# A change to a kernel

A Trainium2 kernel in Tile for eight cores. Each change is traced through the code before it is run; then its result is given, and at the end why.

## The inputs

From the reference program:

~~~python
D_MODEL = 2048
BATCH = 1
SEQ = 256
DEPTH = 1
RWKV_WIDTH = 1024
RWKV_HEAD_DIM = 64
RWKV_HEADS = RWKV_WIDTH // RWKV_HEAD_DIM
DECAY_LORA = 64
ICLR_LORA = 64
GN_EPS = 64e-5
MOBA_WIDTH = 1024
MOBA_HEAD_DIM = 64
MOBA_HEADS = MOBA_WIDTH // MOBA_HEAD_DIM
MOBA_BLOCK = 256
MOBA_TOPK = 3
QUERY_CHUNK = 16
RMS_EPS = 1e-6
NEG_INF = -1e30
IN_SPLITS = (RWKV_WIDTH, RWKV_WIDTH, RWKV_WIDTH, RWKV_WIDTH, DECAY_LORA, ICLR_LORA,
             MOBA_WIDTH, MOBA_WIDTH, MOBA_WIDTH, MOBA_WIDTH, D_MODEL, D_MODEL)
IN_COLS = 4 * RWKV_WIDTH + DECAY_LORA + ICLR_LORA + 4 * MOBA_WIDTH + 2 * D_MODEL
kernel_name = "hybrid_rwkv7_moba_gated_block"
_first_inputs = setup_float32
_narrow_inputs = setup_float32
~~~

## The kernel

This version passes the check below. Lines that stand in the diff are not repeated here, as marked.

~~~python
import numpy as np
import ml_dtypes
import concourse.bass as bass
import concourse.tile as tile
from concourse import mybir
# ... lines 6 to 11 stand in the diff
T = 256
KT = 16
CDEC = float(np.exp(-0.5))
def input_shard_spec():
    spec = {}
    for n in ("mu_r", "mu_k", "mu_v", "w0", "a0", "k_k", "k_a", "r_k", "gn_w", "gn_b"):
        spec[n] = (None, ALL8)
    for n in ("w_decay_up", "w_iclr_up", "w_proj_rwkv", "w_proj_moba", "w_out"):
        spec[n] = (None, None, ALL8)
    return spec
def _consts():
# ... lines 23 to 36 stand in the diff
def kernel(tc, ins, outs):
    nc = tc.nc
    out = outs[0]
    V, S, G, P = nc.vector, nc.scalar, nc.gpsimd, nc.tensor
    pid = nc.sync.partition_id()
    x = ins["x"][0]
    win = ins["w_in"][0].rearrange("(kt p) n -> p kt n", p=128)
    cdram = nc.inline_tensor(_consts(), name="kconsts")
    with (
        tc.sbuf_pool(name="sb", bufs=1) as sb,
        tc.sbuf_pool(name="lv", bufs=3) as lv,
        tc.psum_pool(name="ps", bufs=1) as ps,
    ):
# ... lines 50 to 58 stand in the diff
        ya_all = [st([128, 8, 128], BF, f"ya_all{h}") for h in range(2)]
        m_loc = [st([128, 2, 128], BF, f"m_loc{h}") for h in range(2)]
        m_all = [st([128, 8, 2, 128], BF, f"m_all{h}") for h in range(2)]
        o_loc = [st([128, 256], BF, f"o_loc{h}") for h in range(2)]
        o_all = [st([128, 8, 256], BF, f"o_all{h}") for h in range(2)]
        shared = [yb_all, *ya_all, *m_all, *o_all]
        with tc.collective(
            replica_groups=[list(range(8))], shared_outs=[t[:] for t in shared], sems=7
        ) as cc:
            sem_of = dict(zip([id(t) for t in shared], cc.sems))
            def gather(dst, src, pat):
# ... lines 70 to 114 stand in the diff
            nc.sync.dma_start(out=w_m[:], in_=ins["w_proj_moba"][0].rearrange("(kt p) n -> p kt n", p=128))
            w_r2 = st([128, 8, 256], BF, "w_r2")
            nc.sync.dma_start(out=w_r2[:], in_=ins["w_proj_rwkv"][0].rearrange("(kt p) n -> p kt n", p=128))
            w_o = st([128, KT, 256], BF, "w_o")
# ... lines 119 to 173 stand in the diff
                    P.matmul(acc[:], lhsT=w[:, kt, c0:c0 + 128], rhs=hT[:, kt], start=kt == 0, stop=kt == KT - 1)
                return acc
            def shifted(acc, dst, omu, mu):
                S.activation(out=dst[:], in_=acc[:], func=AF.Copy, scale=omu)
                V.scalar_tensor_tensor(out=dst[:, 1:T], in0=acc[:, 0:T - 1], scalar=mu, in1=dst[:, 1:T],
# ... lines 179 to 185 stand in the diff
            ups = pc([128, T], "ups")
            P.matmul(ups[:], lhsT=wup[0:64, :], rhs=xwa[0:64, :], start=True, stop=True)
            aps_ = pc([128, T], "aps_")
            P.matmul(aps_[:], lhsT=wup[64:128, :], rhs=xwa[64:128, :], start=True, stop=True)
            tu = st([128, T], F32, "tu")
# ... lines 191 to 200 stand in the diff
                rf = cs[:, 128 * c + 64:128 * c + 65]
                V.tensor_scalar(out=refs[:, c:c + 1], in0=rf, scalar1=CDEC / 2, scalar2=None, op0=AL.mult)
                V.tensor_scalar(out=refs[:, 2 + c:3 + c], in0=rf, scalar1=-CDEC / 2, scalar2=None, op0=AL.mult)
            Ei = st([128, 2, 129], F32, "Ei")
            En = st([128, 2, 128], F32, "En")
            for c in range(2):
                S.activation(out=Ei[:, c], in_=cs[:, c * 128:c * 128 + 129], func=AF.Exp, scale=-CDEC / 2,
                             bias=refs[:, c:c + 1])
                S.activation(out=En[:, c], in_=cs[:, c * 128 + 1:c * 128 + 129], func=AF.Exp, scale=CDEC / 2,
                             bias=refs[:, 2 + c:3 + c])
# ... lines 211 to 236 stand in the diff
            V.tensor_tensor(out=k2[:], in0=kf[:], in1=kS[:], op=AL.mult)
            Kt = st([128, 2, 128], BF, "Kt")
# ... lines 239 to 320 stand in the diff
            S.copy(out=W1[:], in_=X[:, 2])
            spm = pc([128, 128], "spm")
            P.matmul(spm[:], lhsT=tok[:, 1], rhs=Vc[:, 0], start=True, stop=False)
            P.matmul(spm[:], lhsT=tok[:, 0], rhs=U[:, 0], start=False, stop=True)
# ... lines 325 to 331 stand in the diff
            V.tensor_copy(out=U[:, 1], in_=X[:, 1])
            bps = pc([128, T], "bps")
            P.matmul(bps[:], lhsT=ones_b, rhs=rk[:], start=True, stop=True)
            bon = st([128, T], F32, "bon")
            V.tensor_tensor(out=bon[:], in0=bps[:], in1=vS[:], op=AL.mult)
            acc = proj(w_za, "acc_za")
            thz = st([128, T], F32, "thz")
            S.activation(out=thz[:], in_=acc[:], func=AF.Tanh, scale=0.5)
            zs = st([128, T], F32, "zs")
            V.scalar_tensor_tensor(out=zs[:], in0=thz[:], scalar=1.0, in1=acc[:], op0=AL.add, op1=AL.mult)
            gz = st([128, T], F32, "gz")
            S.activation(out=gz[:], in_=zs[:], func=AF.Copy, scale=col["gn_w"])
            bz = st([128, T], F32, "bz")
            V.scalar_tensor_tensor(out=bz[:], in0=bon[:], scalar=col["gn_b"], in1=zs[:], op0=AL.add, op1=AL.mult)
            for c in range(2):
# ... lines 347 to 368 stand in the diff
                gather(ya_all[c], ya_loc[c], "R p f -> S p R f")
            def proj_tok(w, name):
                acc = pmm([128, 2, 128], name)
                for tt in range(2):
                    for kt in range(KT):
# ... lines 374 to 381 stand in the diff
                sq_ = st([128, 4, 64], F32, f"sq_{nm}")
# ... lines 383 to 396 stand in the diff
                else:
                    S.copy(out=o_[:], in_=tp_[:].rearrange("p a b -> p (a b)"))
                qk.append(o_)
            qn, kn = qk
            vacc = proj_tok(w_vq, "vacc")
            vB = st([128, 2, 128], BF, "vB")
            S.copy(out=vB[:], in_=vacc[:])
            acc = proj(w_zb, "acc_zb")
            thzb = st([128, T], F32, "thzb")
            S.activation(out=thzb[:], in_=acc[:], func=AF.Tanh, scale=0.5)
# ... lines 407 to 421 stand in the diff
                nm_ = st([128, 2], F32, f"nm{h}")
                V.tensor_scalar(out=nm_[:], in0=mx[:], scalar1=-0.125, scalar2=None, op0=AL.mult)
                pe = st([128, 384], BF, f"pe{h}")
                sm = st([128, 2], F32, f"sm{h}")
                S.activation(out=pe[:, 0:128], in_=sp[:, 0:128], func=AF.Exp, scale=0.125, bias=nm_[:, 0:1],
                             accum_out=sm[:, 0:1])
                S.activation(out=pe[:, 128:384], in_=sp[:, 128:384], func=AF.Exp, scale=0.125, bias=nm_[:, 1:2],
                             accum_out=sm[:, 1:2])
                rc = st([128, 2], F32, f"rc{h}")
# ... lines 431 to 439 stand in the diff
                P.matmul(oP[hs, 128:256], lhsT=vB[:, 1, hs], rhs=PTs[:, h, 2], start=False, stop=True,
                         skip_group_check=True)
            V.tensor_tensor(out=yb_loc[:], in0=oP[:], in1=zsb[:], op=AL.mult)
            gather(yb_all, yb_loc, "R p f -> S p R f")
            gt = []
            for nm, w in (("gb", w_gb), ("ga", w_ga)):
                t = st([128, 2, T], F32, f"th_{nm}")
                for cg in range(2):
                    acc = proj(w, f"acc_{nm}{cg}", cg * 128)
                    S.activation(out=t[:, cg], in_=acc[:], func=AF.Tanh, scale=0.5)
                gt.append(t)
            thb, tha = gt
            pb = pmm([128, 2, T], "pb")
            for cg in range(2):
                for r in range(8):
                    P.matmul(pb[:, cg], lhsT=w_m[:, r, cg * 128:(cg + 1) * 128], rhs=yb_all[:, r],
                             start=r == 0, stop=r == 7)
            tB = st([128, 2, T], F32, "tB")
            V.scalar_tensor_tensor(out=tB[:], in0=thb[:], scalar=1.0, in1=pb[:], op0=AL.add, op1=AL.mult)
            for c in range(2):
                cl = slice(c * 128, (c + 1) * 128)
                pa = pmm([128, 2, 128], f"pa{c}")
                for cg in range(2):
                    for r in range(8):
                        P.matmul(pa[:, cg], lhsT=w_r2[:, r, cg * 128:(cg + 1) * 128], rhs=ya_all[c][:, r],
                                 start=r == 0, stop=r == 7)
                tA = st([128, 2, 128], F32, f"tA{c}")
                V.scalar_tensor_tensor(out=tA[:], in0=tha[:, :, cl], scalar=1.0, in1=pa[:], op0=AL.add, op1=AL.mult)
                V.tensor_tensor(out=m_loc[c][:], in0=tA[:], in1=tB[:, :, cl], op=AL.add)
                gather(m_all[c], m_loc[c], "R p a f -> S p R a f")
            for c in range(2):
                po = pmm([128, 256], f"po{c}")
                for r in range(8):
                    for cg in range(2):
                        P.matmul(po[:], lhsT=m_all[c][:, r, cg], rhs=w_o[:, 2 * r + cg],
                                 start=r + cg == 0, stop=r == 7 and cg == 1)
                V.scalar_tensor_tensor(out=o_loc[c][:], in0=po[:], scalar=0.25, in1=xo[:, c], op0=AL.mult, op1=AL.add)
                gather(o_all[c], o_loc[c], "R p f -> S p R f")
                nc.sync.dma_start(out=out[0, c * 128:(c + 1) * 128, :].rearrange("p (r f) -> p r f", r=8),
                                  in_=o_all[c][:])
~~~

## The check

Each version is built for the chip and then run in the instruction-level simulator with its race detector on. The run must end, and the outputs must be finite and agree with the reference within bounds. A version can fail by a data race, a semaphore race, a deadlock, NaN or inf, wrong values, a read of memory that it has not written, or a refusal by the build. The simulator fills memory that was never written with NaN and refuses most reads of bytes that still belong to an earlier tile. Tile gives a tile its slot at its first write; tiles of one tag take their slots in the order in which the code first writes them, while other ready work may be reordered; a deadlock over slots is found when the kernel is built. The race detector takes semaphore waits and drains, with what follows from them, as order. Queue order serves between TensorE's matmuls and transposes, except in the row-tile case below; on another engine it does not order a compute instruction's write after an earlier compute instruction's read, whatever the distance. It also counts as data races, when nothing orders them, two engines on one PSUM bank and 32-partition quadrant, reads included; two matmuls from different row tiles of one tiling mode into one bank and quadrant; and two Pool instructions in which different Q7 cores both read or both write the same 16 partitions, the cores being counted from each operand's start partition. A wait on an engine's compute instruction covers its earlier compute instructions. Most reads of SBUF or PSUM bytes last written under another tensor's name are refused, padding included.

## Change 1, to the kernel above

~~~diff
--- before.py
+++ after.py
@@ -6,6 +6,7 @@
 ALL8 = ("core_a", "core_b", "hbm")
 BF = mybir.dt.bfloat16
 F32 = mybir.dt.float32
+I32 = mybir.dt.int32
 AL = mybir.AluOpType
 AF = mybir.ActivationFunctionType
 AX = mybir.AxisListType
@@ -23,14 +24,14 @@
     i = np.arange(128)
     blk = (i[:, None] // 64) == (i[None, :] // 64)
     eye = np.eye(128)
+    strict = i[:, None] < i[None, :]
     c = [
         eye,
-        -eye,
         eye - blk / 64.0,
         blk * 1.0,
-        blk / 64.0,
-        -1.0 * (i[:, None] < i[None, :]),
-        -1.0 * (i[:, None] > i[None, :]),
+        strict * 1.0,
+        strict * 1.0,
+        strict.T * 1.0,
         np.where(i[None, :] > i[:, None], -1e30, 0.0),
     ]
     return np.concatenate(c, axis=1).astype(ml_dtypes.bfloat16)
@@ -50,9 +51,11 @@
         def st(shape, dt, name):
             return sb.tile(shape, dt, name=name)
         def pmm(shape, name, dt=F32):
-            return ps.tile(shape, dt, name=name, tag="mm", bufs=3)
+            return ps.tile(shape, dt, name=name, tag="mm", bufs=2)
         def pc(shape, name, dt=F32):
-            return ps.tile(shape, dt, name=name, tag="c", bufs=4)
+            return ps.tile(shape, dt, name=name, tag="c", bufs=3)
+        def pt(shape, name, dt=F32):
+            return ps.tile(shape, dt, name=name, tag="t", bufs=2)
         yb_loc = st([128, T], BF, "yb_loc")
         yb_all = st([128, 8, T], BF, "yb_all")
         ya_loc = [st([128, 128], BF, f"ya_loc{h}") for h in range(2)]
@@ -70,45 +73,61 @@
                 sem = sem_of[id(dst)]
                 inc = cc.remote_dma_broadcast_einops(dst[:], src[:], remote_sem=sem, repeat=pat)
                 cc.wait_inc(sem, inc, acquire=[dst[:]])
+            warm = st([128, 8], F32, "warm")
+            V.memset(warm[:], 0.0)
+            zer = st([128, 384], BF, "zer")
+            V.memset(zer[:], 0.0)
+            rowsA = st([16, 128], BF, "rowsA")
+            rowsB = st([16, 128], BF, "rowsB")
+            V.memset(rowsB[:], 0.0)
             xs = st([128, 2, 2048], BF, "xs")
-            for tt in range(2):
-                for h in range(2):
-                    nc.sync.dma_start(out=xs[:, tt, h * 1024:(h + 1) * 1024],
-                                      in_=x[tt * 128:(tt + 1) * 128, h * 1024:(h + 1) * 1024])
-            cst = st([128, 8, 128], BF, "cst")
-            S.dma_start(out=cst[:, 0], in_=cdram[:, 0:128])
-            ident, negI, cent, ones_b, mean_b, mSU, mSL, causal = (cst[:, k] for k in range(8))
-            zer = st([128, 384], BF, "zer")
-            G.memset(zer[:], 0.0)
-            rows = st([32, 128], BF, "rows")
-            G.memset(rows[:], 0.0)
-            names = ["mu_r", "mu_k", "mu_v", "w0", "a0", "k_k", "k_a", "r_k", "gn_w", "gn_b"]
-            G.dma_start(out=rows[0:16, :], in_=ins["norm_w"][0].rearrange("(a b) -> a b", b=128))
-            for i, n in enumerate(names):
-                G.dma_start(out=rows[16 + i:17 + i, :], in_=ins[n][0:1, :])
-            G.dma_start(out=rows[26:27, 0:64], in_=ins["mu_w"][0:1, :])
-            G.dma_start(out=rows[26:27, 64:128], in_=ins["mu_a"][0:1, :])
-            for i, n in enumerate(("q_norm_w", "k_norm_w")):
-                for h in range(2):
-                    G.dma_start(out=rows[27 + i:28 + i, h * 64:(h + 1) * 64], in_=ins[n][0:1, :])
+            ident = st([128, 128], BF, "ident")
+            cst = st([128, 6, 128], BF, "cst")
+            cent, ones_b, causal = cst[:, 0], cst[:, 1], cst[:, 5]
+            strict2, lower = cst[:, 2:4], cst[:, 4]
+            wup = st([128, 128], BF, "wup")
+            vi = {}
+            def vrow(eng, n):
+                i = vi[n] = len(vi)
+                if n in ("q_norm_w", "k_norm_w"):
+                    eng.dma_start(out=rowsB[i:i + 1, :].rearrange("p (a b) -> p a b", a=2),
+                                  in_=ins[n][0:1, :].unsqueeze(1).broadcast_to([1, 2, 64]))
+                elif n == "mu_l":
+                    eng.dma_start(out=rowsB[i:i + 1, 0:64], in_=ins["mu_w"][0:1, :])
+                    eng.dma_start(out=rowsB[i:i + 1, 64:128], in_=ins["mu_a"][0:1, :])
+                else:
+                    eng.dma_start(out=rowsB[i:i + 1, :], in_=ins[n][0:1, :])
             def wload(name, base, width, dyn=True):
                 t = st([128, KT, width], BF, name)
                 src = win[:, :, bass.ds(pid * width + base, width)] if dyn else win[:, :, base:base + width]
                 nc.sync.dma_start(out=t[:], in_=src)
                 return t
+            S.dma_start(out=ident[:], in_=cdram[:, 0:128])
+            for tt in range(2):
+                for h in range(2):
+                    nc.sync.dma_start(out=xs[:, tt, h * 1024:(h + 1) * 1024],
+                                      in_=x[tt * 128:(tt + 1) * 128, h * 1024:(h + 1) * 1024])
+            G.dma_start(out=rowsA[:], in_=ins["norm_w"][0].rearrange("(a b) -> a b", b=128))
+            S.activation(out=warm[:], in_=warm[:], func=AF.Exp)
             w_l = wload("w_l", 4096, 128, dyn=False)
-            S.dma_start(out=cst[:, 1:8], in_=cdram[:, 128:1024].rearrange("p (a b) -> p a b", b=128))
-            wup = st([128, 128], BF, "wup")
-            S.dma_start(out=wup[0:64, :], in_=ins["w_decay_up"][0])
-            S.dma_start(out=wup[64:128, :], in_=ins["w_iclr_up"][0])
+            for n in ("w0", "a0", "mu_l", "mu_k", "k_k", "k_a"):
+                vrow(G, n)
+            S.dma_start(out=cst[:], in_=cdram[:, 128:896].rearrange("p (a b) -> p a b", b=128))
             w_k = wload("w_k", 1024, 128)
+            vrow(nc.sync, "mu_r")
+            vrow(nc.sync, "r_k")
+            vrow(nc.sync, "mu_v")
+            G.dma_start(out=wup[0:64, :], in_=ins["w_decay_up"][0])
+            G.dma_start(out=wup[64:128, :], in_=ins["w_iclr_up"][0])
             w_r = wload("w_r", 0, 128)
+            for n in ("gn_w", "gn_b", "q_norm_w", "k_norm_w"):
+                vrow(nc.sync, n)
             w_v = wload("w_v", 2048, 128)
+            w_za = wload("w_za", 3072, 128)
             w_q = wload("w_q", 4224, 128)
             w_kq = wload("w_kq", 5248, 128)
             w_vq = wload("w_vq", 6272, 128)
             w_zb = wload("w_zb", 7296, 128)
-            w_za = wload("w_za", 3072, 128)
             w_gb = wload("w_gb", 10368, 256)
             w_ga = wload("w_ga", 8320, 256)
             w_m = st([128, 8, 256], BF, "w_m")
@@ -119,55 +138,98 @@
             nc.sync.dma_start(out=w_o[:], in_=ins["w_out"][0].rearrange("(kt p) n -> p kt n", p=128))
             xo = st([128, 2, 256], BF, "xo")
             nc.sync.dma_start(out=xo[:], in_=x[:, bass.ds(pid * 256, 256)].rearrange("(tt p) f -> p tt f", p=128))
-            vps = pc([128, 32], "vps", BF)
-            P.transpose(out=vps[:], in_=rows[:], identity=ident[0:32, 0:32])
-            vec = st([128, 32], F32, "vec")
-            V.tensor_copy(out=vec[:], in_=vps[:])
-            gv = vec[:, 0:16]
-            col = {n: vec[:, 16 + i:17 + i] for i, n in enumerate(names + ["mu_l", "qn", "kn"])}
-            om = st([128, 4], F32, "om")
-            V.tensor_scalar(out=om[:, 0:3], in0=vec[:, 16:19], scalar1=-1.0, scalar2=1.0, op0=AL.mult, op1=AL.add)
-            V.tensor_scalar(out=om[:, 3:4], in0=col["mu_l"], scalar1=-1.0, scalar2=1.0, op0=AL.mult, op1=AL.add)
-            hw = st([128, 2], F32, "hw")
-            V.tensor_scalar(out=hw[:], in0=vec[:, 19:21], scalar1=0.5, scalar2=None, op0=AL.mult)
-            ka = st([128, 2], F32, "ka")
-            V.tensor_scalar(out=ka[:, 0:1], in0=col["k_a"], scalar1=0.5, scalar2=None, op0=AL.mult)
-            V.tensor_scalar(out=ka[:, 1:2], in0=col["k_a"], scalar1=-0.5, scalar2=1.0, op0=AL.mult, op1=AL.add)
-            ss = st([128, 2, 2], F32, "ss")
-            sqj = st([128, 2, 1024], BF, "sqj")
-            for h in range(2):
-                S.activation(out=sqj[:, 0], in_=xs[:, 0, h * 1024:(h + 1) * 1024], func=AF.Square,
-                             accum_out=ss[:, 0, h:h + 1])
-                V.tensor_tensor_reduce(out=sqj[:, 1], in0=xs[:, 1, h * 1024:(h + 1) * 1024],
-                                       in1=xs[:, 1, h * 1024:(h + 1) * 1024], scale=1.0, scalar=0.0,
-                                       op0=AL.mult, op1=AL.add, accum_out=ss[:, 1, h:h + 1])
+            one = st([128, T], F32, "one")
+            G.memset(one[:], 1.0)
             nhalf = st([128, 8], F32, "nhalf")
             G.memset(nhalf[:], -0.5)
-            def rsqrt(src, n, scale, eps, name):
+            M0 = [[st([128, 5, 128], BF, f"M0{c}{h}") for h in range(2)] for c in range(2)]
+            for c in range(2):
+                for h in range(2):
+                    G.memset(M0[c][h][:, 0:4], 0.0)
+            cs = st([128, T + 1], F32, "cs")
+            G.memset(cs[:, 0:1], 0.0)
+            X = ps.tile([128, 3, 2, 64], F32, name="X", tag="X", bufs=1)
+            for _ in range(16):
+                P.matmul(X[:].rearrange("p a b c -> p (a b c)"), lhsT=zer[:, 0:128], rhs=zer[:], start=True,
+                         stop=False, skip_group_check=True)
+            vpsA = pc([128, 16], "vpsA", BF)
+            P.transpose(out=vpsA[:], in_=rowsA[:], identity=ident[0:16, 0:16])
+            gv = st([128, 16], F32, "gv")
+            V.tensor_copy(out=gv[:], in_=vpsA[:])
+            ss = st([128, 2, 3], F32, "ss")
+            sqj = st([128, 2, 1024], BF, "sqj")
+            def sumsq(eng, tt, lo, hi, k):
+                sl = xs[:, tt, lo:hi]
+                if eng is S:
+                    S.activation(out=sqj[:, 0, 0:hi - lo], in_=sl, func=AF.Square, accum_out=ss[:, tt, k:k + 1])
+                else:
+                    V.tensor_tensor_reduce(out=sqj[:, 1, 0:hi - lo], in0=sl, in1=sl, scale=1.0, scalar=0.0,
+                                           op0=AL.mult, op1=AL.add, accum_out=ss[:, tt, k:k + 1])
+            def rsqrt_pool(src, n, scale, eps, name):
                 v = st([128, n], F32, f"{name}_v")
                 V.tensor_scalar(out=v[:], in0=src, scalar1=scale, scalar2=eps, op0=AL.mult, op1=AL.add)
                 r = st([128, n], F32, f"{name}_r")
                 G.tensor_tensor(out=r[:], in0=v[:], in1=nhalf[:, 0:n], op=AL.pow)
                 return r
+            def rsqrt_dve(src, n, scale, eps, name):
+                v = st([128, n], F32, f"{name}_v")
+                V.tensor_scalar(out=v[:], in0=src, scalar1=scale, scalar2=eps, op0=AL.mult, op1=AL.add)
+                r = st([128, n], F32, f"{name}_r")
+                t = st([128, n], F32, f"{name}_t")
+                V.tensor_scalar(out=r[:].bitcast(I32), in0=v[:].bitcast(I32), scalar1=-0.5, scalar2=1597463007.0,
+                                op0=AL.mult, op1=AL.add)
+                for _ in range(2):
+                    V.tensor_tensor(out=t[:], in0=r[:], in1=r[:], op=AL.mult)
+                    V.scalar_tensor_tensor(out=t[:], in0=t[:], scalar=-0.5, in1=v[:], op0=AL.mult, op1=AL.mult)
+                    V.scalar_tensor_tensor(out=r[:], in0=t[:], scalar=1.5, in1=r[:], op0=AL.add, op1=AL.mult)
+                return r
             diag = []
             for tt in range(2):
+                sumsq(S, tt, 0, 1024, 0)
+                if tt == 0:
+                    sumsq(V, tt, 1024, 2048, 1)
+                else:
+                    sumsq(V, tt, 1024, 1536, 1)
+                    sumsq(S, tt, 1536, 2048, 2)
                 s1 = st([128, 1], F32, f"s1{tt}")
-                V.tensor_tensor(out=s1[:], in0=ss[:, tt, 0:1], in1=ss[:, tt, 1:2], op=AL.add)
-                rstd = rsqrt(s1[:], 1, 1.0 / 2048, 1e-6, f"rstd{tt}")
+                V.reduce_sum(out=s1[:], in_=ss[:, tt, 0:2 + tt], axis=AX.X)
+                rstd = rsqrt_pool(s1[:], 1, 1.0 / 2048, 1e-6, f"rstd{tt}")
                 dg = st([128, 128], BF, f"dg{tt}")
-                V.tensor_scalar(out=dg[:], in0=ident, scalar1=rstd[:, 0:1], scalar2=None, op0=AL.mult)
+                V.tensor_scalar(out=dg[:], in0=ident[:], scalar1=rstd[:, 0:1], scalar2=None, op0=AL.mult)
                 diag.append(dg)
             hT = st([128, KT, T], BF, "hT")
             for q in range(8):
-                tp = pc([128, 2, T], f"tp{q}")
+                tp = (pc, pt)[q % 2]([128, 2, T], f"tp{q}")
                 for tt in range(2):
                     for j in range(2):
                         kt = q * 2 + j
                         P.matmul(tp[:, j, tt * 128:(tt + 1) * 128], lhsT=xs[:, tt, kt * 128:(kt + 1) * 128],
                                  rhs=diag[tt][:], start=True, stop=True)
-                S.activation(out=hT[:, 2 * q], in_=tp[:, 0], func=AF.Copy, scale=gv[:, 2 * q:2 * q + 1])
-                V.tensor_scalar(out=hT[:, 2 * q + 1], in0=tp[:, 1], scalar1=gv[:, 2 * q + 1:2 * q + 2], scalar2=None,
-                                op0=AL.mult)
+                if q % 2:
+                    for j in range(2):
+                        S.activation(out=hT[:, 2 * q + j], in_=tp[:, j], func=AF.Copy,
+                                     scale=gv[:, 2 * q + j:2 * q + j + 1])
+                else:
+                    V.tensor_tensor(out=hT[:, 2 * q:2 * q + 2], in0=tp[:],
+                                    in1=gv[:, 2 * q:2 * q + 2].unsqueeze(2).broadcast_to([128, 2, T]), op=AL.mult)
+            vps = pc([128, 16], "vps", BF)
+            P.transpose(out=vps[:], in_=rowsB[:], identity=ident[0:16, 0:16])
+            vec = st([128, 16], F32, "vec")
+            V.tensor_copy(out=vec[:], in_=vps[:])
+            col = {n: vec[:, i:i + 1] for n, i in vi.items()}
+            om = {}
+            for n in ("mu_l", "mu_k", "mu_r", "mu_v"):
+                om[n] = st([128, 1], F32, f"om_{n}")
+                G.tensor_scalar(out=om[n][:], in0=col[n], scalar1=-1.0, scalar2=1.0, op0=AL.mult, op1=AL.add)
+            hw = st([128, 2], F32, "hw")
+            G.tensor_scalar(out=hw[:], in0=vec[:, 0:2], scalar1=0.5, scalar2=None, op0=AL.mult)
+            ka = st([128, 2], F32, "ka")
+            G.tensor_scalar(out=ka[:, 0:1], in0=col["k_a"], scalar1=0.5, scalar2=None, op0=AL.mult)
+            G.tensor_scalar(out=ka[:, 1:2], in0=col["k_a"], scalar1=-0.5, scalar2=1.0, op0=AL.mult, op1=AL.add)
+            kkh = st([128, 1], F32, "kkh")
+            G.tensor_scalar(out=kkh[:], in0=col["k_k"], scalar1=-0.5, scalar2=None, op0=AL.mult)
+            qkw = st([128, 1], F32, "qkw")
+            G.tensor_tensor(out=qkw[:], in0=col["q_norm_w"], in1=col["k_norm_w"], op=AL.mult)
             def proj(w, name, c0=0):
                 acc = pmm([128, T], name)
                 for kt in range(KT):
@@ -179,7 +241,7 @@
                                        op0=AL.mult, op1=AL.add)
             acc = proj(w_l, "acc_l")
             xl = st([128, T], F32, "xl")
-            shifted(acc, xl, om[:, 3:4], col["mu_l"])
+            shifted(acc, xl, om["mu_l"][:], col["mu_l"])
             xwa = st([128, T], BF, "xwa")
             S.activation(out=xwa[0:64], in_=xl[0:64], func=AF.Tanh)
             V.tensor_copy(out=xwa[64:128], in_=xl[64:128])
@@ -191,10 +253,6 @@
             S.activation(out=tu[:], in_=ups[:], func=AF.Tanh, scale=0.5, bias=hw[:, 0:1])
             ta = st([128, T], F32, "ta")
             S.activation(out=ta[:], in_=aps_[:], func=AF.Tanh, scale=0.5, bias=hw[:, 1:2])
-            one = st([128, T], F32, "one")
-            G.memset(one[:], 1.0)
-            cs = st([128, T + 1], F32, "cs")
-            G.memset(cs[:, 0:1], 0.0)
             V.tensor_tensor_scan(out=cs[:, 1:T + 1], data0=one[:], data1=tu[:], initial=0.0, op0=AL.add, op1=AL.add)
             refs = st([128, 5], F32, "refs")
             for c in range(2):
@@ -211,26 +269,32 @@
             S.activation(out=refs[:, 4:5], in_=refs[:, 1:2], func=AF.Exp, scale=-1.0, bias=refs[:, 0:1])
             acc = proj(w_k, "acc_k")
             kS = st([128, T], F32, "kS")
-            shifted(acc, kS, om[:, 1:2], col["mu_k"])
+            shifted(acc, kS, om["mu_k"][:], col["mu_k"])
             ksq = st([128, T], BF, "ksq")
             S.activation(out=ksq[:], in_=kS[:], func=AF.Square, scale=col["k_k"])
-            kss = pc([128, T], "kss")
-            P.matmul(kss[:], lhsT=ones_b, rhs=ksq[:], start=True, stop=True)
-            kmx = st([128, T], F32, "kmx")
-            V.tensor_scalar(out=kmx[:], in0=kss[:], scalar1=1e-24, scalar2=None, op0=AL.max)
+            kss = pc([128, 2, 2], "kss")
+            for c in range(2):
+                P.matmul(kss[:, c], lhsT=ksq[:, c * 128:(c + 1) * 128], rhs=ones_b[:, ::64], start=True, stop=True)
+            kmx = st([128, 4], F32, "kmx")
+            V.tensor_scalar(out=kmx[:], in0=kss[:].rearrange("p a b -> p (a b)"), scalar1=1e-24, scalar2=None,
+                            op0=AL.max)
+            rec = st([128, 4, 64], BF, "rec")
             V.reciprocal(out=kmx[:], in_=kmx[:])
+            V.tensor_copy(out=rec[:], in_=kmx[:].unsqueeze(2).broadcast_to([128, 4, 64]))
+            rbc = pc([128, 2, 128], "rbc")
+            for c in range(2):
+                P.matmul(rbc[:, c], lhsT=rec[:, 2 * c:2 * c + 2].rearrange("p a b -> p (a b)"), rhs=ident[:], start=True,
+                         stop=True)
             RA = st([128, 2, 2, 128], BF, "RA")
-            V.scalar_tensor_tensor(out=RA[:, :, 1], in0=kS[:].rearrange("p (c t) -> p c t", c=2), scalar=col["k_k"],
+            V.scalar_tensor_tensor(out=RA[:, :, 0], in0=kS[:].rearrange("p (c t) -> p c t", c=2), scalar=col["k_k"],
                                    in1=Ei[:, :, 0:128], op0=AL.mult, op1=AL.mult)
-            kkh = st([128, 1], F32, "kkh")
-            V.tensor_scalar(out=kkh[:], in0=col["k_k"], scalar1=0.5, scalar2=None, op0=AL.mult)
             b2 = st([128, T], F32, "b2")
             V.scalar_tensor_tensor(out=b2[:], in0=ta[:], scalar=1.0, in1=kS[:], op0=AL.add, op1=AL.mult)
             b3 = st([128, 2, 128], F32, "b3")
             V.scalar_tensor_tensor(out=b3[:], in0=b2[:].rearrange("p (c t) -> p c t", c=2), scalar=kkh[:], in1=En[:],
                                    op0=AL.mult, op1=AL.mult)
             Bt = st([128, 2, 128], BF, "Bt")
-            V.tensor_tensor(out=Bt[:], in0=b3[:], in1=kmx[:].rearrange("p (c t) -> p c t", c=2), op=AL.mult)
+            V.tensor_tensor(out=Bt[:], in0=b3[:], in1=rbc[:], op=AL.mult)
             kf = st([128, T], F32, "kf")
             G.tensor_scalar(out=kf[:], in0=ta[:], scalar1=ka[:, 0:1], scalar2=ka[:, 1:2], op0=AL.mult, op1=AL.add)
             k2 = st([128, T], F32, "k2")
@@ -239,82 +303,74 @@
             V.tensor_tensor(out=Kt[:], in0=k2[:].rearrange("p (c t) -> p c t", c=2), in1=En[:], op=AL.mult)
             acc = proj(w_r, "acc_r")
             rS = st([128, T], F32, "rS")
-            shifted(acc, rS, om[:, 0:1], col["mu_r"])
-            V.tensor_tensor(out=RA[:, :, 0], in0=rS[:].rearrange("p (c t) -> p c t", c=2), in1=Ei[:, :, 1:129],
+            shifted(acc, rS, om["mu_r"][:], col["mu_r"])
+            V.tensor_tensor(out=RA[:, :, 1], in0=rS[:].rearrange("p (c t) -> p c t", c=2), in1=Ei[:, :, 1:129],
                             op=AL.mult)
             rk = st([128, T], BF, "rk")
             V.scalar_tensor_tensor(out=rk[:], in0=rS[:], scalar=col["r_k"], in1=k2[:], op0=AL.mult, op1=AL.mult)
             acc = proj(w_v, "acc_v")
             vS = st([128, T], BF, "vS")
-            shifted(acc, vS, om[:, 2:3], col["mu_v"])
+            shifted(acc, vS, om["mu_v"][:], col["mu_v"])
             vcp = pc([128, 2, 128], "vcp")
             for c in range(2):
                 P.matmul(vcp[:, c], lhsT=vS[:, c * 128:(c + 1) * 128], rhs=cent, start=True, stop=True)
             Vc = st([128, 2, 128], BF, "Vc")
             S.copy(out=Vc[:], in_=vcp[:])
             tkp = pc([128, 2, 128], "tkp", BF)
-            P.transpose(out=tkp[:, 0], in_=Bt[:, 0], identity=ident)
-            P.transpose(out=tkp[:, 1], in_=Kt[:, 0], identity=ident)
+            P.transpose(out=tkp[:, 0], in_=Bt[:, 0], identity=ident[:])
+            P.transpose(out=tkp[:, 1], in_=Kt[:, 0], identity=ident[:])
             tok = st([128, 2, 128], BF, "tok")
             S.copy(out=tok[:], in_=tkp[:])
-            NA = [lv.tile([128, 2, 2, 128], BF, name=f"NA0_{c}", tag=f"NA{c}") for c in range(2)]
-            MM = [[st([128, 3, 128], BF, f"MM{c}{h}") for h in range(2)] for c in range(2)]
-            aP = []
             for h in range(2):
                 hs = slice(h * 64, h * 64 + 64)
-                ap_ = pc([128, 2, 128], f"pA{h}")
+                pA = pc([128, 2, 128], f"pA{h}")
                 for c in range(2):
-                    P.matmul(ap_[:, c], lhsT=RA[hs, c, 1], rhs=Bt[hs, c], start=True, stop=True)
-                aP.append(ap_)
-            for c in range(2):
-                for h in range(2):
-                    V.tensor_tensor(out=NA[c][:, h, 1], in0=aP[h][:, c], in1=mSL, op=AL.mult)
+                    P.matmul(pA[:, c], lhsT=RA[hs, c, 0], rhs=Bt[hs, c], start=True, stop=True)
+                for c in range(2):
+                    V.copy_predicated(out=M0[c][h][:, 0], mask=lower, data=pA[:, c])
             for c in range(2):
                 for h in range(2):
                     hs = slice(h * 64, h * 64 + 64)
                     pp = pc([128, 2, 2, 128], f"pp{c}{h}")
                     P.matmul(pp[:, 0], lhsT=Bt[hs, c], rhs=RA[hs, c], start=True, stop=True)
                     P.matmul(pp[:, 1], lhsT=Kt[hs, c], rhs=RA[hs, c], start=True, stop=True)
-                    V.tensor_tensor(out=NA[c][:, h, 0], in0=pp[:, 0, 1], in1=mSU, op=AL.mult)
-                    raw = lv.tile([128, 3, 128], F32, name=f"raw{c}{h}", tag="raw")
-                    S.copy(out=raw[:, 0:2], in_=pp[:, :, 0])
-                    S.mul(out=raw[:, 2], in_=pp[:, 1, 1], mul=-1.0)
-                    G.affine_select(out=MM[c][h][:, 0:2], in_=raw[:, 0:2], pattern=[[0, 2], [1, 128]],
+                    V.copy_predicated(out=M0[c][h][:, 1:4:2], mask=strict2, data=pp[:, :, 0])
+                    raw = lv.tile([128, 2, 128], BF, name=f"raw{c}{h}", tag="raw")
+                    S.copy(out=raw[:], in_=pp[:, :, 1])
+                    G.affine_select(out=M0[c][h][:, 2:5:2], in_=raw[:], pattern=[[0, 2], [1, 128]],
                                     compare_op=AL.is_ge, fill=0.0, base=0, channel_multiplier=-1)
-                    G.affine_select(out=MM[c][h][:, 2], in_=raw[:, 2], pattern=[[1, 128]],
-                                    compare_op=AL.is_gt, fill=0.0, base=0, channel_multiplier=-1)
-            X = ps.tile([128, 3, 2, 64], F32, name="X", tag="X", bufs=1)
-            P.matmul(X[:].rearrange("p a b c -> p (a b c)"), lhsT=ident, rhs=zer[:], start=True, stop=False,
-                     skip_group_check=True)
-            P.matmul(X[:, 2], lhsT=RA[:, 1, 1], rhs=negI, start=False, stop=False, skip_group_check=True)
-            for c in range(2):
-                for h in range(2):
-                    P.matmul(X[:, c, h], lhsT=MM[c][h][:, 2], rhs=Vc[:, c, h * 64:h * 64 + 64], start=False,
+            P.matmul(X[:, 2], lhsT=RA[:, 1, 0], rhs=ident[:], start=False, stop=False, skip_group_check=True)
+            for c in range(2):
+                for h in range(2):
+                    P.matmul(X[:, c, h], lhsT=M0[c][h][:, 3], rhs=Vc[:, c, h * 64:h * 64 + 64], start=False,
                              stop=False, skip_group_check=True)
+            NA = [[M0[c][h][:, 0:2] for h in range(2)] for c in range(2)]
             for lev in range(7):
+                new = [[None, None], [None, None]]
+                if lev < 6:
+                    k = 2 if lev < 5 else 1
+                    for c in (1, 0):
+                        sq = pc([128, 2, 2, 128], f"sq{lev}{c}")
+                        for h in range(2):
+                            if lev < 5:
+                                P.matmul(sq[:, h, 0], lhsT=NA[c][h][:, 1], rhs=NA[c][h][:, 0], start=True, stop=True)
+                            P.matmul(sq[:, h, 1], lhsT=NA[c][h][:, 0], rhs=NA[c][h][:, 1], start=True, stop=True)
+                            nx = lv.tile([128, 2, 128], BF, name=f"NA{lev + 1}_{c}{h}", tag=f"NA{c}{h}")
+                            sl = slice(2 - k, 2)
+                            if h:
+                                V.tensor_copy(out=nx[:, sl], in_=sq[:, h, sl])
+                            else:
+                                S.copy(out=nx[:, sl], in_=sq[:, h, sl])
+                            new[c][h] = nx[:]
                 Xs = lv.tile([128, 3, 2, 64], BF, name=f"Xs{lev}", tag="Xs")
-                S.copy(out=Xs[:], in_=X[:])
-                for h in range(2):
-                    P.matmul(X[:, 0, h], lhsT=NA[0][:, h, 0], rhs=Xs[:, 0, h], start=False, stop=lev == 6,
+                S.copy(out=Xs[:, 1:3], in_=X[:, 1:3])
+                V.tensor_copy(out=Xs[:, 0], in_=X[:, 0])
+                for h in range(2):
+                    P.matmul(X[:, 1:3, h], lhsT=NA[1][h][:, 1], rhs=Xs[:, 1:3, h], start=False, stop=lev == 6,
                              skip_group_check=True)
-                    P.matmul(X[:, 1:3, h], lhsT=NA[1][:, h, 0], rhs=Xs[:, 1:3, h], start=False, stop=lev == 6,
+                    P.matmul(X[:, 0, h], lhsT=NA[0][h][:, 1], rhs=Xs[:, 0, h], start=False, stop=lev == 6,
                              skip_group_check=True)
-                if lev < 6:
-                    for c in range(2):
-                        sq = pc([128, 2, 2, 128], f"sq{lev}{c}")
-                        nx = lv.tile([128, 2, 2, 128], BF, name=f"NA{lev + 1}_{c}", tag=f"NA{c}")
-                        for h in range(2):
-                            P.matmul(sq[:, h, 0], lhsT=NA[c][:, h, 1], rhs=NA[c][:, h, 0], start=True, stop=True)
-                            if lev < 5:
-                                P.matmul(sq[:, h, 1], lhsT=NA[c][:, h, 0], rhs=NA[c][:, h, 1], start=True, stop=True)
-                        if lev < 5:
-                            if c:
-                                V.tensor_copy(out=nx[:], in_=sq[:])
-                            else:
-                                S.copy(out=nx[:], in_=sq[:])
-                        else:
-                            V.tensor_copy(out=nx[:, :, 0], in_=sq[:, :, 0])
-                        NA[c] = nx
+                NA = new
             U = st([128, 2, 128], BF, "U")
             V.tensor_copy(out=U[:, 0], in_=X[:, 0])
             W1 = st([128, 128], BF, "W1")
@@ -325,7 +381,7 @@
             Sbd = st([128, 128], BF, "Sbd")
             V.scalar_tensor_tensor(out=Sbd[:], in0=spm[:], scalar=refs[:, 4:5], in1=ones_b, op0=AL.mult, op1=AL.mult)
             w1p = pc([128, 128], "w1p", BF)
-            P.transpose(out=w1p[:], in_=W1[:], identity=ident)
+            P.transpose(out=w1p[:], in_=W1[:], identity=ident[:])
             W1T = st([128, 128], BF, "W1T")
             S.copy(out=W1T[:], in_=w1p[:])
             P.matmul(X[:, 1], lhsT=W1T[:], rhs=Sbd[:], start=False, stop=True, skip_group_check=True)
@@ -347,22 +403,22 @@
                 cl = slice(c * 128, (c + 1) * 128)
                 Y = pc([128, 2, 64], f"Y{c}")
                 if c:
-                    P.matmul(Y[:], lhsT=RA[:, 1, 0], rhs=Sbd[:], start=True, stop=False, skip_group_check=True)
+                    P.matmul(Y[:], lhsT=RA[:, 1, 1], rhs=Sbd[:], start=True, stop=False, skip_group_check=True)
                 for h in range(2):
                     hs = slice(h * 64, h * 64 + 64)
-                    P.matmul(Y[:, h], lhsT=MM[c][h][:, 1], rhs=Vc[:, c, hs], start=c == 0, stop=False,
+                    P.matmul(Y[:, h], lhsT=M0[c][h][:, 4], rhs=Vc[:, c, hs], start=c == 0, stop=False,
                              skip_group_check=True)
-                    P.matmul(Y[:, h], lhsT=MM[c][h][:, 0], rhs=U[:, c, hs], start=False, stop=True,
+                    P.matmul(Y[:, h], lhsT=M0[c][h][:, 2], rhs=U[:, c, hs], start=False, stop=True,
                              skip_group_check=True)
                 ysq = st([128, 64], BF, f"ysq{c}")
                 yss = st([128, 2], F32, f"yss{c}")
                 for h in range(2):
                     S.activation(out=ysq[:], in_=Y[:, h], func=AF.Square, accum_out=yss[:, h:h + 1])
-                yr = rsqrt(yss[:], 2, 1.0 / 64, 64e-5, f"yr{c}")
+                yr = rsqrt_pool(yss[:], 2, 1.0 / 64, 64e-5, f"yr{c}")
                 yn = st([128, 2, 64], BF, f"yn{c}")
                 V.tensor_tensor(out=yn[:], in0=Y[:], in1=yr[:].unsqueeze(2).broadcast_to([128, 2, 64]), op=AL.mult)
                 ytp = pc([128, 128], f"ytp{c}", BF)
-                P.transpose(out=ytp[:], in_=yn[:].rearrange("p a b -> p (a b)"), identity=ident)
+                P.transpose(out=ytp[:], in_=yn[:].rearrange("p a b -> p (a b)"), identity=ident[:])
                 y1 = st([128, 128], F32, f"y1{c}")
                 V.tensor_tensor(out=y1[:], in0=ytp[:], in1=gz[:, cl], op=AL.mult)
                 V.tensor_tensor(out=ya_loc[c][:], in0=y1[:], in1=bz[:, cl], op=AL.add)
@@ -374,8 +430,6 @@
                         P.matmul(acc[:, tt], lhsT=hT[:, kt, tt * 128:(tt + 1) * 128], rhs=w[:, kt],
                                  start=kt == 0, stop=kt == KT - 1)
                 return acc
-            qkw = st([128, 1], F32, "qkw")
-            V.tensor_tensor(out=qkw[:], in0=col["qn"], in1=col["kn"], op=AL.mult)
             qk = []
             for nm, w in (("qn", w_q), ("kn", w_kq)):
                 acc = proj_tok(w, f"acc_{nm}")
@@ -383,14 +437,14 @@
                 S.activation(out=sq_[:], in_=acc[:].rearrange("p a (h d) -> p (a h) d", h=2), func=AF.Square)
                 ms = st([128, 4], F32, f"ms_{nm}")
                 V.tensor_reduce(out=ms[:], in_=sq_[:], axis=AX.X, op=AL.add)
-                rr = rsqrt(ms[:], 4, 1.0 / 64, 1e-6, f"rr_{nm}")
+                rr = rsqrt_dve(ms[:], 4, 1.0 / 64, 1e-6, f"rr_{nm}")
                 nt = st([128, 4, 64], BF, f"nt_{nm}")
                 V.tensor_tensor(out=nt[:], in0=acc[:].rearrange("p a (h d) -> p (a h) d", h=2),
                                 in1=rr[:].unsqueeze(2).broadcast_to([128, 4, 64]), op=AL.mult)
-                tp_ = pc([128, 2, 128], f"tp_{nm}", BF)
+                tp_ = pt([128, 2, 128], f"tp_{nm}", BF)
                 for tt in range(2):
                     P.transpose(out=tp_[:, tt], in_=nt[:, 2 * tt:2 * tt + 2].rearrange("p a b -> p (a b)"),
-                                identity=ident)
+                                identity=ident[:])
                 o_ = st([128, T], BF, f"o_{nm}")
                 if nm == "qn":
                     S.activation(out=o_[:], in_=tp_[:].rearrange("p a b -> p (a b)"), func=AF.Copy, scale=qkw[:])
@@ -407,15 +461,15 @@
             zsb = st([128, T], F32, "zsb")
             V.scalar_tensor_tensor(out=zsb[:], in0=thzb[:], scalar=1.0, in1=acc[:], op0=AL.add, op1=AL.mult)
             PTs = st([128, 2, 3, 128], BF, "PTs")
-            oP = pc([128, T], "oP")
+            oP = pt([128, T], "oP")
             for h in range(2):
                 hs = slice(h * 64, h * 64 + 64)
-                sp = pc([128, 384], f"sp{h}")
+                sp = pt([128, 384], f"sp{h}")
                 P.matmul(sp[:, 0:128], lhsT=qn[hs, 0:128], rhs=kn[hs, 0:128], start=True, stop=False)
-                P.matmul(sp[:, 0:128], lhsT=ident, rhs=causal, start=False, stop=True)
+                P.matmul(sp[:, 0:128], lhsT=ident[:], rhs=causal, start=False, stop=True)
                 P.matmul(sp[:, 128:384], lhsT=qn[hs, 128:256], rhs=kn[hs, 0:256], start=True, stop=False,
                          skip_group_check=True)
-                P.matmul(sp[:, 256:384], lhsT=ident, rhs=causal, start=False, stop=True, skip_group_check=True)
+                P.matmul(sp[:, 256:384], lhsT=ident[:], rhs=causal, start=False, stop=True, skip_group_check=True)
                 mx = st([128, 2], F32, f"mx{h}")
                 V.reduce_max(out=mx[:, 0:1], in_=sp[:, 0:128], axis=AX.X)
                 V.reduce_max(out=mx[:, 1:2], in_=sp[:, 128:384], axis=AX.X)
@@ -431,9 +485,9 @@
                 V.reciprocal(out=rc[:], in_=sm[:])
                 V.tensor_scalar(out=pe[:, 0:128], in0=pe[:, 0:128], scalar1=rc[:, 0:1], scalar2=None, op0=AL.mult)
                 V.tensor_scalar(out=pe[:, 128:384], in0=pe[:, 128:384], scalar1=rc[:, 1:2], scalar2=None, op0=AL.mult)
-                ptp = pc([128, 3, 128], f"ptp{h}", BF)
+                ptp = pt([128, 3, 128], f"ptp{h}", BF)
                 for j in range(3):
-                    P.transpose(out=ptp[:, j], in_=pe[:, j * 128:(j + 1) * 128], identity=ident)
+                    P.transpose(out=ptp[:, j], in_=pe[:, j * 128:(j + 1) * 128], identity=ident[:])
                 V.tensor_copy(out=PTs[:, h], in_=ptp[:])
                 P.matmul(oP[hs, 0:256], lhsT=vB[:, 0, hs], rhs=PTs[:, h, 0:2], start=True, stop=False,
                          skip_group_check=True)
~~~

### Trace

1. The diff, hunk by hunk.
- Header: adds `I32`.
- `_consts`: drops `-eye` and `blk / 64.0`, adds positive masks; seven blocks, 896 columns.
- Pools: tag "mm" goes 3 to 2, "c" 4 to 3, new tag "t" has 2.
- Loads: `rowsA`, `rowsB`, `ident` and a six-block `cst` replace `rows` and the old `cst`; vector rows go out on G and sync, `wup` on G.
- Preparation: `M0` and `X` are initialised early; new `sumsq`, `rsqrt_pool`, `rsqrt_dve`; `tp` alternates "c" and "t"; `om`, `hw`, `ka`, `kkh`, `qkw` move to G.
- Key norm: `kss` becomes [128,2,2], with `rec` and `rbc` added.
- Triangular solve: `RA` planes swap, `kkh` changes sign, `M0` replaces `MM` and level-0 `NA`; squares come before the X update, in tiles per (c,h).
- Tail: `om`, `ident[:]`, `pt` and `rsqrt_dve` are substituted.

2. PSUM space: 2 ("mm") + 3 ("c") + 2 ("t") + 1 ("X") = 8 tiles. The largest, `tp`, `sq`, `pp` and `pb`, hold 512 fp32 = 2 KiB. Eight banks exist, so this fits exactly.

3. Does a smaller tag deadlock? In "t", `oP` is created before `sp0` but first written after `ptp0`. The first-write order is sp0, ptp0, oP, sp1, ptp1. sp0 takes A and ptp0 takes B. oP takes A, since sp0's last reader (the second Exp) precedes ptp0. sp1 takes B after `V.tensor_copy(out=PTs[:, h], ...)`. ptp1 takes B after sp1's Exps, which do not depend on oP. oP lives to `yb_loc` with no further request behind it.
In "c" the peaks are ups+aps_, kss+rbc, two or three `pp` and `sq` tiles, and Y+ytp; each needs only predecessors whose readers come earlier. In "mm", `pb` ends at `tB`, and each acc ends before the tile two places later is needed. No cycle appears.

4. Constants. `cdram[:, 128:896]` is 768 columns, six blocks: 0 cent, 1 ones, 2 and 3 strict, 4 strict.T, 5 causal. The slices `cst[:, 0]`, `[:, 1]`, `[:, 2:4]`, `[:, 4]`, `[:, 5]` match. Every former name (`negI`, `mean_b`, `mSU`, `mSL`, `rows`, `names`) has lost its readers.

5. Row indices. `vi` runs w0 0, a0 1, mu_l 2, mu_k 3, k_k 4, k_a 5, mu_r 6, r_k 7, mu_v 8, gn_w 9, gn_b 10, q 11, k 12. `vec[:, 0:2]` is therefore w0, a0, as `hw` wants. Rows 13 to 15 are never loaded; are they NaN through the transpose? `V.memset(rowsB[:], 0.0)` covers them. The broadcast q/k source repeats elements only on the source side, which the Trainium skill's DMA page allows.

6. Could the sync loads be casts? That page says a casting DMA is SWDGE only, and some vector rows leave G for sync. `xs` and the weights load on sync into bf16 without a cast, but the vectors' own dtype is not printed. Nothing printed shows a mismatch; this remains a small open risk.

7. Sums of squares. tt=0: S 0..1024 to k 0, V 1024..2048 to k 1, sum over `ss[:, 0, 0:2]`. tt=1: k 0, 1, 2 cover 1024+512+512, sum over 0:3. Every column is counted once, and the unwritten `ss[:, 0, 2]` is not read.

8. `rsqrt_dve`. In fp32, the int bits times -0.5 plus 1597463007 give about 1.06e9, with rounding near 64 units against a 2^23 mantissa. That is a valid seed. Newton: t = r², t = -0.5·t·v, r = (t+1.5)·r; twice leaves about 5e-6. The Vector engine converts integer operands to fp32 arithmetic, as needed here; no bitvec op is mixed in.

9. Key norm. `ones_b[:, ::64]` picks columns 0 and 64, the two heads' indicators. `kss[:, c]` is [t, head]. `rec[:, 2c:2c+2]` flattens to [t, 128], and `rbc[:, c]` = rec.T @ ident = [channel, t], the layout of `b3`. The bf16 reciprocal adds one rounding beside Bt's own. `Bt` has one PSUM input, `rbc`, and one SBUF input.

10. Signs. The old form had N = -(a·B), X = -(a·K)V and W = -a. Now Bt is negated by `scalar1=-0.5`, so N is the same with a positive mask; X and W start positive, so U and W1 flip. Then Bt·U in `spm` and `M0[..][:, 2]`·U in Y are unchanged, while K terms carry Vc directly. `W1T` @ Sbd also flips, consistently with X[:, 1]. The answer agrees.

11. Plane order. `pA` rows are t of a, columns s of B: mask i>j, plane 0. `pp[:, :, 0]` (a columns) goes to planes 1 and 3 under i<j. `pp[:, :, 1]` (r columns) goes through `affine_select` to planes 2 and 4, f-p>=0 including the diagonal. Readers: NA[1] = plane 1, K·a = 3, Y uses 4 with Vc and 2 with U. All match. Do unmasked elements hold anything unwritten? `G.memset(M0[c][h][:, 0:4], 0.0)` zeroes them; plane 4 is written whole.

12. Levels. lev 0: `sq[:,h,0]` = NA1.T@NA0 = N² lower, `sq[:,h,1]` the transpose; X is then updated with N. lev 3: N^8 applied, N^16 made. lev 5: k=1, only plane 1 is written, `sl=slice(1,2)` copies it alone, and lev 6 reads only plane 1. In lev 5, NA0 is still needed and lev 4 made it with k=2. The product reaches N^64, seven factors. Tag NA{c}{h} has three slots, enough for old and new.

13. Bank sharing. In `sq`, S copies head 0 while P writes head 1 of the same bank. Tile orders same-bank accesses of two engines within a tensor: P's head 1 waits for S, and V follows P. `X[:, 1:3]` on S and `X[:, 0]` on V are one tensor, likewise ordered, as are V's `copy_predicated` and S's `raw` copy on `pp`. Row tiles h=0 and h=1 go to separate tiles in `pA` and `pp`.

14. X accumulation. Sixteen matmuls with `start=True` on zeros set the bits and write 0 over all 384 columns; `zer` is memset by V first. Later `start=False` matmuls add. No other group uses that bank.

15. `copy_predicated` operands: a bf16 mask in SBUF, fp32 data in PSUM, bf16 output in SBUF, shapes [128,128] and [128,2,128] on all three. Only one tensor comes from PSUM and all start at partition 0. The Trainium skill does not say which mask dtypes are allowed; a refusal is possible but no printed line shows one.

16. SBUF: M0 adds 2048 bytes over MM, `raw` frees 3072, NA is equal at 6144, `kmx` shrinks. No growth matters. The Pool ops all start at partition 0, so no cores cross.

17. Weighing: the arithmetic, slots and bank order hold on the printed lines. The riskiest new access is `V.copy_predicated` into M0, whose kept elements are closed by the memset; its mask dtype is the main doubt (H), then the sync loads' dtype. The forecast is a pass.

Verdict before the run: it passes the check (chance of passing: 73 in 100).

### Result

The version was refused by the build.

~~~text
AssertionError: copy_predicated: mask has dtype dt.bfloat16, which must be a 1-, 2- or 4-byte integer dtype (int8, uint8, int16, uint16, int32 or uint32); the engine tests the mask's raw bits, so pass a same-size integer bitcast of a float mask, e.g. mask.bitcast(dt.uint32) (the compiler back end: "Expect argument datatype to be of type" followed by those six)
~~~

## Trying a fix

Step 15, weighed again in step 17, named this doubt. The message's `dt.bfloat16` mask is `lower` or `strict2`, both slices of bf16 `cst`. Both `V.copy_predicated` calls need a same-size integer view; one bitcast at the shared definition supplies it to both, with 1.0 nonzero and 0.0 zero bits.

~~~diff
--- before.py
+++ after.py
@@ -85,5 +85,6 @@
             cst = st([128, 6, 128], BF, "cst")
             cent, ones_b, causal = cst[:, 0], cst[:, 1], cst[:, 5]
-            strict2, lower = cst[:, 2:4], cst[:, 4]
+            strict2 = cst[:, 2:4].bitcast(mybir.dt.uint16)
+            lower = cst[:, 4].bitcast(mybir.dt.uint16)
             wup = st([128, 128], BF, "wup")
             vi = {}
~~~

`mybir.dt.uint16` keeps two bytes per element, so shapes and strides stay. The mask bits become 0x3F80 or 0x0000, which select the same elements as before, and neither name has another reader. No tile or byte is added. The remaining risk is what the refusal hid: a rule on fp32 PSUM data with a bf16 output, the sync loads' dtype, or a slot order. None is visible in the printed lines, so a pass is likelier. Chance of passing: 74 in 100.

The patched version passed the check.

The run confirms that the uint16 views are accepted and that the results agree with the reference; the patched version was not run on a chip. It also clears the forecast's other doubts for this check: fp32 PSUM data with a bf16 output, the dtype of the sync loads and the slot order. The patch cures the fault, adds no order and gives up nothing of the change. The patch makes two bitcasts, one in the definition of each mask, not one shared bitcast as the try says. Both printed `V.copy_predicated` calls are covered, so no other place needs mending.

## Why change 1 failed

The rule that decides comes from the builder's assertion: `copy_predicated` tests its mask's raw bits, so the mask has to have a 1-, 2- or 4-byte integer dtype and a bf16 one is refused. In the passing kernel before the change the triangular constants were arithmetic operands, as in `in1=mSL, op=AL.mult`, where bf16 is an ordinary input and no mask rule applies.

On a chip. The build refuses this version, so no program exists and nothing reaches a chip.

The trace in hindsight. Step 15 reached the right place and closed it wrongly. It listed "a bf16 mask in SBUF" and ended with "no printed line shows one", so the absence of a printed refusal served as permission. Printed code gave a warning: `copy_predicated` is new among the printed lines, its masks are float views of `cst`, and nothing converts them, although the same change bitcasts to `I32` in `rsqrt_dve`.

Step 17 named mask dtype as the main doubt but still forecast a pass. Step 6's doubt, a cast on the sync queue, is not a fault: those loads stand unchanged in the patched version, which passed.

Step 12's "N^8 applied, N^16 made" at lev 3 is right, and `lev` 0 to 6 gives its seven factors.

To carry over. When a change swaps a multiply by a 0/1 float constant for `copy_predicated`, check the mask's dtype first: it must be a 1-, 2- or 4-byte integer dtype, and a float mask is passed as an integer view of the same element size, as the builder's message states.
